# A change to a kernel

A Trainium2 kernel in raw Bass. Each change is traced through the code before it is run; then its result is given, and at the end why.

## The inputs

From the reference program:

~~~python
D_MODEL = 1024
BATCH = 1
SEQ = 256
DEPTH = 1
HEAD_DIM = 64
D_MIX = D_MODEL
MOBA_HEADS = (D_MIX // 2) // HEAD_DIM
NSA_HEADS = (D_MIX // 2) // HEAD_DIM
NSA_KV_GROUPS = 2
MOBA_BLOCK = 256
MOBA_TOPK = 3
MOBA_QCHUNK = 32
NSA_CMP_LEN = 32
NSA_CMP_STRIDE = 16
NSA_CMP_HIDDEN = 256
NSA_SLC_BLOCK = 64
NSA_SLC_TOPN = 16
NSA_WINDOW = 512
NSA_QCHUNK = 64
NSA_N_GATES = 3
REL_BUCKETS = 32
REL_MAX_EXACT = REL_BUCKETS // 2
REL_MAX_DIST = 128
N_BIAS_HEADS = MOBA_HEADS + NSA_HEADS
D_FF = 2816
RMS_EPS = 1e-6
PROJ_SIZES = (MOBA_HEADS * HEAD_DIM,) * 3 + (NSA_HEADS * HEAD_DIM,) + (NSA_KV_GROUPS * HEAD_DIM,) * 6 + (NSA_HEADS * NSA_N_GATES,)
D_IN_PROJ = sum(PROJ_SIZES)
PROJ_SPLITS = tuple(int(s) for s in np.cumsum(PROJ_SIZES)[:-1])
MIX_WIDTH = D_MODEL
PLE_DIM = 256
DA_WIDTH = MIX_WIDTH // 2
DA_HEADS = 4
DA_V_DIM = DA_WIDTH // DA_HEADS
DA_HEAD_DIM = DA_V_DIM // 2
ROT_DIM = DA_HEAD_DIM // 4
ROPE_THETA = 500000.0
Q_BLOCK = 128
HG_HEADS = 4
CHUNK = 64
def setup_inputs(seed=0):
    out = dict(first_inputs(seed))
    for name, value in second_inputs(seed + 1).items():
        if name != "x":
            out[name + "_2"] = value
    return out
def setup_inputs(seed=0):
    import zlib
    import numpy as np
    out = dict(_drawn_inputs(seed))
    spreads = {}
    factors = {'cmp_pos_k': 3.38,
     'lam_q1_2': 6.765,
     'lam_k1_2': 5.739,
     'lam_q2_2': 174.272,
     'hg_lb_gamma_2': 3.766,
     'hg_norm_g_2': 2.847,
     'ffn_conv_b_2': 6.377,
     'norm_ple_g_2': 21.254,
     'lam_k2_2': 64.0,
     'da_subln_g_2': 3.359,
     'norm_ffn_g_2': 2.862}
    for name, (base, spread) in spreads.items():
        noise = np.random.default_rng([zlib.crc32(name.encode()), seed]).standard_normal(out[name].shape)
        drawn = base * np.exp(spread * noise) if base else spread * noise
        out[name] = jnp.asarray(drawn.astype(out[name].dtype))
    for name, factor in factors.items():
        out[name] = (out[name] * factor).astype(out[name].dtype)
    return out
~~~

## The kernel

This version passes the check below. Parts that the changes do not touch are left out, as marked.

~~~python
import math
from contextlib import ExitStack
import numpy as np
import concourse.bass as bass
from concourse import mybir
F32 = mybir.dt.float32
F32R = mybir.dt.float32r
BF16 = mybir.dt.bfloat16
I32 = mybir.dt.int32
ALU = mybir.AluOpType
ACT = mybir.ActivationFunctionType
AX = mybir.AxisListType
P = 128
S = 256
M = S // P
D = 1024
KT = D // P
DFF = 2816
HID = 256
STEPS = DFF // HID
HD = 64
UNIT = 1024
RING = 6
# ... lines 24 to 27 left out
LAMBDA_INIT = 0.8 - 0.6
# ... lines 29 to 56 left out
C_ID = 0
C_LEVEL = C_ID + P
C_BUCKET = C_LEVEL + 7 * P
REV = 384
# ... lines 61 to 81 left out
def program(nc, t, out):
    ctx = ExitStack()
    with ctx:
# ... lines 85 to 87 left out
        def sem(name):
            if name not in sems:
                sems[name] = ctx.enter_context(nc.semaphore(name))
            return sems[name]
        raw = sb("w_raw", RING * UNIT)
        whi = sb("w_hi", RING * UNIT, F32R)
        wlo = sb("w_lo", RING * UNIT, F32R)
        x = sb("x", M * D)
        xg = sb("xg", KT * S)
        xhi = sb("x_hi", KT * S, F32R)
        xlo = sb("x_lo", KT * S, F32R)
        hhi = sb("h_hi", 2 * S, F32R)
        hlo = sb("h_lo", 2 * S, F32R)
        sg = sb("sg", 2 * HID)
        hb = sb("hb", M * 2 * HID)
        cv = sb("cv", 2 * S)
# ... lines 104 to 108 left out
        small = sb("small", 512)
        ARENA = 19800
        arena = sb("arena", ARENA)
        bank = [ctx.enter_context(nc.psum_tensor(f"bank{i}", [P, 512], F32)) for i in range(8)]
        def av(off, shape, p0=0, np_=P, tensor=arena, row=ARENA):
            n = 1
            for s_ in shape:
                n *= s_
            dims, step = [], n
            for s_ in shape:
                step //= s_
                dims.append([step, s_])
            return bass.AP(tensor=tensor[:].tensor, offset=p0 * row + off, ap=[[row, np_]] + dims)
        def raw_ap(tensor, row, off, dims, p0=0, np_=P):
            return bass.AP(tensor=tensor[:].tensor, offset=p0 * row + off, ap=[[row, np_]] + dims)
# ... lines 124 to 136 left out
        KC = a1.take(512)
        VC = a1.take(512)
# ... lines 139 to 144 left out
        EX = a1.take(2 * REV)
# ... lines 146 to 165 left out
        QT0 = a2.take(1024)
        AT = a2.take(2048)
        HV = a2.take(1024)
        HGS = a2.take(1024)
        DQT = a2.take(1024)
        DKT = a2.take(1024)
        DV = a2.take(1024)
        DE = a2.take(1024)
# ... lines 174 to 179 stand in the diff
        subln = hb[:, 768:896]
        posi = sb("posi", M, I32)
        SS, MS, RSTD = 0, 2, 4
        NM, DEN, RC, CF = 8, 160, 208, 256
        GATES = 32
        RST8, LB, OML, LBT, LAM, LAMT = 304, 308, 316, 324, 340, 344
        COS, SIN, TRIG = 352, 368, 384
# ... lines 187 to 190 left out
        def sm(off, n=1, p0=0, np_=P):
            return small[p0:p0 + np_, off:off + n]
        ident = con[:, C_ID:C_ID + P]
# ... lines 194 to 269 left out
        def _(sp):
# ... lines 271 to 301 left out
            def step(base, wg, wu, wd, i, first=False):
                for j in range(6):
                    slot = (base + 4 + j) % RING
                    if not first or 4 + j >= RING:
                        sp.wait_ge(sem("lo_done"), i * 6 - lo_shift(base) + (base + 4 + j - 6 - RING + 1))
                    if j < 4:
                        load_gu(slot, wg, wu, j, bass.ds(i * HID, HID))
                    else:
                        load_down(slot, wd, bass.ds(i * HID + (j - 4) * P - HID, P))
# ... lines 311 to 324 left out
            for base, name in ((U_CK, "cmp_w1_k"), (U_CV, "cmp_w1_v")):
# ... lines 326 to 328 left out
                for j in range(4):
                    room(base + j)
                    slot = (base + j) % RING
                    for b in range(2):
                        sp.dma_start(dst(slot)[:, b * 512:(b + 1) * 512].rearrange("p (k n) -> p k n", k=2),
                                     w1[:, 4 * j + 2 * b:4 * j + 2 * b + 2, :]).then_inc(sem(f"landed{slot}"), 16)
# ... lines 335 to 361 left out
        def _(pe):
            def three(out_, hi, lo, wh, wl, start, stop):
                pe.matmul(out_, hi, wh, start=start, stop=False)
                pe.matmul(out_, hi, wl, start=False, stop=False)
                return pe.matmul(out_, lo, wh, start=False, stop=stop)
            def xT(tensor, k, m):
                return tensor[:, k * S + m * P:k * S + (m + 1) * P]
            def k_unit(slot, j, banks, w=512, at=None):
                at = j if at is None else at
                wh = whi[:, slot * UNIT:(slot + 1) * UNIT].rearrange("p (k n) -> p k n", k=2)
                wl = wlo[:, slot * UNIT:(slot + 1) * UNIT].rearrange("p (k n) -> p k n", k=2)
                for m in range(M):
                    for kk in range(2):
                        k = 2 * at + kk
# ... lines 376 to 381 stand in the diff
                for kk in range(2):
                    k = 2 * at + kk
                    mm = three(bank[bank_][:, :], xT(xhi, k, m), xT(xlo, k, m), wh[:, kk, :], wl[:, kk, :],
                               first and kk == 0, last_k and kk == 1)
                if m == M - 1:
                    mm.then_inc(sem("w_used"), 1)
            def tile_passes(u, banks, w=512, ready=None, nrm=None, between=None):
                for m in range(M):
                    for j in range(4):
                        if ready is not None and j % 2 == 0:
                            pe.wait_ge(sem("xlo_done"), ready + 2 * m + j // 2 + 1)
                        if m == 0:
                            pe.wait_ge(*lo_ready(u + j + 1))
                        slot = (u + j) % RING
                        wh = whi[:, slot * UNIT:(slot + 1) * UNIT].rearrange("p (k n) -> p k n", k=2)
                        wl = wlo[:, slot * UNIT:(slot + 1) * UNIT].rearrange("p (k n) -> p k n", k=2)
                        for kk in range(2):
                            k = 2 * j + kk
                            last = three(bank[banks[m]][:, 0:w], xT(xhi, k, m), xT(xlo, k, m),
                                         wh[:, kk, 0:w], wl[:, kk, 0:w], (j, kk) == (0, 0), (j, kk) == (3, 1))
                        if m == M - 1:
                            last.then_inc(sem("w_used"), 1)
                        elif j == 3:
                            last.then_inc(sem("tile0_full"), 1)
                        if nrm is not None and (m, j) == (0, 0):
                            norm_chunk(nrm, 3)
                        if between:
                            between(m, j)
            def down_unit(slot, kt, first, stop=False):
                wh = whi[:, slot * UNIT:(slot + 1) * UNIT]
                wl = wlo[:, slot * UNIT:(slot + 1) * UNIT]
                for m in range(M):
                    for n in range(2):
                        a = slice(kt * S + m * P, kt * S + (m + 1) * P)
                        c = slice(n * 512, (n + 1) * 512)
                        mm = three(bank[2 + 2 * m + n][:, :], hhi[:, a], hlo[:, a], wh[:, c], wl[:, c],
                                   first, stop)
                mm.then_inc(sem("w_used"), 1)
# ... lines 420 to 433 stand in the diff
                        mm = three(bank[2 + ch][:, :], hhi[:, a], hlo[:, a], whi[:, o:o + 512],
                                   wlo[:, o:o + 512], False, b == 1)
                    if ch < 3:
                        mm.then_inc(sem("acc_full"), 1)
                    else:
                        mm.then_inc(sem("w_used"), 2)
                    if ch >= 1:
                        norm_chunk(nxt, ch - 1)
            def turn(conv):
                for g in range(2 if conv else 1):
                    for kt in range(2):
                        for m in range(M):
# ... lines 446 to 477 stand in the diff
                down(1, first=True)
                with pe.Fori(2, STEPS - 1) as i:
# ... lines 480 to 486 stand in the diff
                if n == 0:
                    pe.wait_ge(sem(f"x_in{c}"), 16)
                else:
                    pe.wait_ge(sem("nx_ready"), NX_BASE[n] + c + 1)
                if 4 * n + c >= 2:
                    pe.wait_ge(sem("xg_done"), 4 * n + c - 1)
                for k in range(4):
                    mm = pe.transpose(bank[6 + c % 2][:, k * P:(k + 1) * P],
                                      x[:, m * D + h * 512 + k * P:m * D + h * 512 + (k + 1) * P], ident)
                mm.then_inc(sem("nt_full"), 1)
            def kblock(u, banks, w=512, between=None, order=(0, 1, 2, 3)):
                for j in range(4):
                    pe.wait_ge(*lo_ready(u + j + 1))
                    k_unit((u + j) % RING, j, banks, w, order[j])
                    if between:
                        between(j)
            def tgroup(g, src):
# ... lines 504 to 514 left out
            def columns():
# ... lines 516 to 518 left out
                pe.transpose(bank[7][:, P:P + ROWS_B], rows_b, ident[0:ROWS_B, 0:ROWS_B]).then_inc(sem("cols_full"), 1)
# ... lines 520 to 528 left out
            pe.transpose(bank[4][:, 0:8], rows_a[0:8, :], ident[0:8, 0:8]).then_inc(sem("gain0_full"), 1)
# ... lines 530 to 553 left out
            for s_, base in ((0, U_CK), (1, U_CV)):
                pe.wait_ge(sem("z_done"), s_ + 1)
                for j in range(4):
                    u = base + j
                    pe.wait_ge(*lo_ready(u + 1))
                    for kk in range(4):
# ... lines 560 to 562 left out
                        last = three(bank[4 + s_][0:30, 0:256], hhi[:, zs], hlo[:, zs],
                                     whi[:, c:c + 256], wlo[:, c:c + 256], k == 0, k == 15)
                    last.then_inc(sem("w_used"), 1)
# ... lines 566 to 690 left out
                        mm.then_inc(sem("w_used"), 2)
# ... lines 692 to 737 left out
            def out_proj(base, nxt, order=(0, 1, 2, 3), halfway=None):
                kblock(base, (2, 4), between=halfway, order=order)
                def between(m, j):
# ... lines 741 to 744 left out
            def tgroup2(g, p):
# ... lines 746 to 748 left out
                for q in range(2):
                    for m in range(M):
                        src = av(STG2 + STG2_AT[p] * 1024 + m * 512 + (2 * (g % 2) + q) * P, [P])
# ... lines 752 to 886 left out
        def _(act):
            def split(v):
                if v >= UNITS:
                    return
                slot = v % RING
                act.wait_ge(sem(f"landed{slot}"), 32 * (v // RING + 1))
                if v >= RING:
                    act.wait_ge(sem("w_used"), v - RING + 1)
                act.activation(whi[:, slot * UNIT:(slot + 1) * UNIT], raw[:, slot * UNIT:(slot + 1) * UNIT],
                               ACT.Copy).then_inc(sem("hi_done"), 1)
            def split_step(base, i, j):
                v0 = base + 4 + j
                slot = v0 % RING
                act.wait_ge(sem(f"landed{slot}"), i * 32 + 32 * (v0 // RING + 1))
                act.wait_ge(sem("w_used"), i * 6 + (v0 - RING + 1))
                act.activation(whi[:, slot * UNIT:(slot + 1) * UNIT], raw[:, slot * UNIT:(slot + 1) * UNIT],
                               ACT.Copy).then_inc(sem("hi_done"), 1)
            def norm_hi(n, chunks=range(4)):
                for c in chunks:
                    act.wait_ge(sem("xg_done"), 4 * n + c + 1)
                    act.activation(chunk_T(xhi, c), chunk_T(xg, c), ACT.Copy).then_inc(sem("xhi_done"), 1)
            def squares(n, src, tiles=range(M)):
                for m in tiles:
                    if 2 * n + m:
                        act.wait_ge(sem("ss_done"), 2 * n + m)
                    act.activation(junk[:, :], src[:, m * D:(m + 1) * D], ACT.Square,
                                   accum_out=sm(SS + m)).then_inc(sem("ss_done"), 1)
            def roots(n):
                act.wait_ge(sem("ms_done"), 2 * n + 2)
                act.activation(sm(RSTD, 2), sm(MS, 2), ACT.Sqrt).then_inc(sem("rstd_done"), 1)
                act.wait_ge(sem("rstd_done"), n + 1)
            def stats(n, src):
                squares(n, src)
                roots(n)
            def norm_stats(n, st):
                norm_hi(n, (0, 1))
                squares(st, x, (0,))
                norm_hi(n, (2, 3))
# ... lines 925 to 967 stand in the diff
                    act.activation(hb[:, 0:512], bank[0][:, :], ACT.Copy, scale=sm(RSTD)).then_inc(sem("h_done"), 1)
                else:
                    act.activation(sg[:, 0:HID], bank[0][:, 0:HID], ACT.Silu, scale=sm(RSTD)).then_inc(sem("silu_done"), 1)
                split(base + RING)
                if not conv:
                    act.wait_ge(sem("w_used"), base + 4)
                    act.activation(sg[:, HID:2 * HID], bank[1][:, 0:HID], ACT.Silu,
                                   scale=sm(RSTD + 1)).then_inc(sem("silu_done"), 1)
                for j in range(1, 4):
                    split(base + j + RING)
                if f == 1:
# ... lines 979 to 1003 stand in the diff
                          ).then_inc(sem("gain0_in"), 16)
            for c in (2, 3):
                act.dma_start(x_chunk(c), x_rows(c)).then_inc(sem(f"x_in{c}"), 16)
            norm_hi(0, (0, 1))
# ... lines 1008 to 1024 left out
            def staged(p, u_end):
                if STG_FREE.get(p, 0):
                    act.wait_ge(sem("tg_full"), STG_FREE[p])
                act.wait_ge(sem("w_used"), u_end)
                r, b = sm(RSTD), bank[4 if p == 1 else 0]
                if p == 0:
                    act.activation(av(VW, [P]), b[:, 128:256], ACT.Copy, scale=r)
                    act.activation(sm(GATES, 24), b[:, 256:280], ACT.Copy, scale=r).then_inc(sem("gates_raw"), 1)
                    act.activation(av(STG, [2, 2, HD]), dup(b, 0, 2), ACT.Copy, scale=r).then_inc(sem("pj_done"), 1)
                elif p == 1:
                    act.activation(av(VS, [P]), b[:, 384:512], ACT.Copy, scale=r)
                    act.activation(av(STG, [6, 2, HD]), dup(b, 0, 6), ACT.Copy, scale=r).then_inc(sem("pj_done"), 1)
                elif p == 7:
                    act.activation(av(VA, [512]), b[:, :], ACT.Copy, scale=r).then_inc(sem("pj_done"), 1)
                else:
                    act.activation(av(STG, [512]), b[:, :], ACT.Copy, scale=r).then_inc(sem("pj_done"), 1)
            for p, u in ((0, U_KW), (1, U_KC), (2, U_QB)):
                for j in range(3):
                    split(u + j + RING)
                    if p == 2 and j == 2:
                        act.wait_ge(sem("zf_done"), 2)
                        act.activation(hhi[:, 0:480], av(Z, [480]), ACT.Copy).then_inc(sem("zhi_done"), 1)
# ... lines 1047 to 1057 left out
            for s_, u in ((0, U_CK), (1, U_CV)):
                for j in range(4):
                    split(u + j + RING)
                if s_ == 0:
                    act.wait_ge(sem("zf_done"), 4)
                    act.wait_ge(sem("w_used"), U_CK + 4)
                    act.activation(hhi[:, 0:480], av(Z + 480, [480]), ACT.Copy).then_inc(sem("zhi_done"), 1)
                    filler()
                    filler()
                act.wait_ge(sem("w_used"), u + 4)
# ... lines 1068 to 1086 left out
            def late_hi():
                for m in range(M):
                    act.wait_ge(sem("late_full"), m + 1)
                    act.activation(chunk_T(xhi, 2 * m + 1), bank4(2 + m), ACT.Copy).then_inc(sem("late_hi"), 1)
# ... lines 1091 to 1153 left out
                act.wait_ge(sem("w_used"), u_end)
# ... lines 1155 to 1223 left out
            act.activation(hhi[:, :], bank[0][:, :], ACT.Copy).then_inc(sem("phi_done"), 1)
# ... lines 1225 to 1230 left out
            def gate(n, m):
                act.activation(av(STG2 + 512 * (2 * n + m), [512]), bank[(0, 6)[n] + m][:, :], ACT.Sigmoid,
                               scale=sm(RSTD + m)).then_inc(sem("gate_done"), 1)
# ... lines 1234 to 1236 left out
            def last_root(m):
                act.wait_ge(sem("ms_done"), 14 + 2 * m + 2)
                act.activation(sm(RST8 + m), sm(MS + m), ACT.Sqrt).then_inc(sem("rstd_done"), 1)
            act.wait_ge(sem("w_used"), U_GATE + 4)
# ... lines 1241 to 1253 left out
            act.wait_ge(sem("w_used"), UNITS)
# ... lines 1255 to 1261 left out
        def _(dve):
# ... lines 1263 to 1269 left out
            def split_step(base, i, j):
                v0 = base + 4 + j
                s_ = slice((v0 % RING) * UNIT, (v0 % RING + 1) * UNIT)
                dve.wait_ge(sem("hi_done"), i * 6 + (v0 + 1))
                dve.tensor_tensor(wlo[:, s_], raw[:, s_], whi[:, s_].bitcast(F32), ALU.subtract
                                  ).then_inc(sem("lo_done"), 1)
            def scaled(n, gain, c):
                dve.wait_ge(sem("nt_full"), 4 * n + c + 1)
                g = cols_a[:, gain + 4 * (c % 2):gain + 4 * (c % 2) + 4].unsqueeze(2).to_broadcast([P, 4, P])
                dve.tensor_tensor(chunk_T(xg, c), bank4(6 + c % 2), g, ALU.mult).then_inc(sem("xg_done"), 1)
# ... lines 1280 to 1285 left out
            def rstd(n):
# ... lines 1287 to 1290 left out
                dve.wait_ge(sem("rstd_done"), n + 1)
            def out_proj(base, n, gain, st, first=0):
                update = add_proj(base)
                for j in range(first, 4):
# ... lines 1295 to 1303 left out
                scaled(n, gain, 3)
                split(base + 5 + RING)
                rstd(st)
                for j in (6, 7):
# ... lines 1308 to 1327 stand in the diff
                    w = cols_b[:, :].rearrange("p (j k) -> p j k", j=4)
                    src = w[:, :, 2 * i - 2:2 * i] if isinstance(i, int) else w[:, :, bass.ds(i * 2 - 2, 2)]
# ... lines 1330 to 1352 stand in the diff
                        conv_taps(i)
                        conv_mul(i)
# ... lines 1355 to 1395 stand in the diff
                    if c < 3:
                        dve.wait_ge(sem("acc_full"), 3 * f + c + 1)
                    else:
                        dve.wait_ge(sem("w_used"), base + 6 * STEPS)
# ... lines 1400 to 1402 left out
            def add_proj(base):
                def update(c):
                    if c == 1:
                        dve.wait_ge(sem("tile0_full"), TILE0_OUT[base])
                    else:
                        dve.wait_ge(sem("w_used"), base + 4 * (c % 2) + 4)
# ... lines 1409 to 1438 left out
            def small_values():
                dve.tensor_tensor(mx, g0[:, :, 0, :], g0[:, :, 1, :], ALU.max).then_inc(sem("lbs"), 1)
                chain("lbs", 1)
                for l in range(2):
                    dve.tensor_tensor(tmp[:, :, l, :], g0[:, :, l, :], mx, ALU.subtract).then_inc(
                        sem("lbs") if l == 0 else sem("pre_exp"), 1)
                dve.wait_ge(sem("lam_in"), 64)
# ... lines 1446 to 1449 left out
            def angles():
                dve.wait_ge(sem("con2_in"), 16)
                dve.wait_ge(sem("pos_in"), 16)
                ang, kk, rc, gt = (sm(TRIG + 16 * i, 16) for i in (0, 2, 1, 3))
# ... lines 1454 to 1458 left out
                dve.tensor_scalar(kk, ang, 1.0 / (2 * math.pi), ROUND, ALU.mult, ALU.add).then_inc(sem("trig"), 1)
                chain("trig", 3)
                dve.tensor_scalar(kk, kk, ROUND, None, ALU.subtract).then_inc(sem("trig"), 1)
                chain("trig", 4)
                for n, part in enumerate(TWO_PI):
                    dve.scalar_tensor_tensor(ang, kk, -part, ang, ALU.mult, ALU.add).then_inc(sem("trig"), 1)
# ... lines 1465 to 1495 left out
                dve.wait_ge(sem("w_used"), u_end)
# ... lines 1497 to 1512 left out
            def z(s_):
                dve.wait_ge(sem("tg_done"), 2 + s_)
                src = (KC, VC)[s_]
# ... lines 1516 to 1625 left out
            def o_out(a):
# ... lines 1627 to 1634 left out
                elif a < 16:
# ... lines 1636 to 1641 left out
                    for m in range(M):
                        o = xg[:, m * D + 512 + h * HD:m * D + 512 + (h + 1) * HD]
                        more = o if a % 2 else av(OC + 512 * m + h * HD, [HD])
                        last = dve.scalar_tensor_tensor(o, b[:, REV + m * HD:REV + (m + 1) * HD],
# ... lines 1646 to 1717 left out
                    dve.wait_ge(sem("w_used"), U_OUT1 + 8)
# ... lines 1719 to 1745 left out
                dve.wait_ge(sem("w_used"), U_IN2 + 4 * p + 4)
# ... lines 1747 to 1861 left out
                        dve.wait_ge(sem("vec_done"), 1)
# ... lines 1863 to 1917 left out
            dve.tensor_tensor(hlo[:, :], bank[0][:, :], hhi[:, :].bitcast(F32), ALU.subtract).then_inc(sem("plo_done"), 1)
# ... lines 1919 to 1938 left out
            def last_scale(m):
                dve.wait_ge(sem("rstd_done"), 7 + m + 1)
# ... lines 1941 to 1954 left out
        def _(pool):
            def lo(n):
                for c in range(4):
                    pool.wait_ge(sem("xhi_done"), 4 * n + c + 1)
                    pool.tensor_tensor(chunk_T(xlo, c), chunk_T(xg, c), chunk_T(xhi, c).bitcast(F32), ALU.subtract
                                       ).then_inc(sem("xlo_done"), 1)
            for to, r0, nr, src in row_loads:
                pool.dma_start(to[r0:r0 + nr, :], src).then_inc(sem("rows_in"), 16)
            lo(0)
            pool.dma_start(av(TABX, [16], 0, NB), t["rel_bias"]).then_inc(sem("tab_in"), 16)
            pool.dma_start(con[:, C_BUCKET:C_ALL], t["con"][:, C_BUCKET:C_ALL]).then_inc(sem("con2_in"), 16)
            pool.wait_ge(*lo_ready(14))
            w2k = t["cmp_w2_k"][0].rearrange("(t p) d -> p t d", p=P)
            for e in range(2):
                pool.dma_start(raw_ap(cv, 2 * S, e * HD, [[P, 2], [1, HD]]), w2k).then_inc(sem("w2_in"), 16)
            pool.dma_start(raw_ap(cv, 2 * S, 256, [[HD, 2], [1, HD]]), t["cmp_w2_v"][0].rearrange("(t p) d -> p t d", p=P)
                           ).then_inc(sem("w2_in"), 16)
            for i, name in enumerate(("lam_q1_2", "lam_k1_2", "lam_q2_2", "lam_k2_2")):
                pool.dma_start(lam_in[:, i * HD:(i + 1) * HD], t[name][0].partition_broadcast(P)).then_inc(sem("lam_in"), 16)
            for i, name in enumerate(("da_subln_g_2", "hg_norm_g_2")):
                pool.dma_start(hb[:, 768 + i * P:896 + i * P], t[name][0].partition_broadcast(P)).then_inc(sem("vec_in"), 16)
            with nc.allow_non_contiguous_dma(reason="256 positions"):
                pool.dma_start(posi[:, :], t["positions_2"].rearrange("b (m p) -> p (b m)", p=P)).then_inc(sem("pos_in"), 16)
            pool.dma_start(gainb[:, :], t["norm_final"].partition_broadcast(P)).then_inc(sem("gain_in"), 16)
            pool.dma_start(con[:, C_LEVEL:C_BUCKET], t["con"][:, C_LEVEL:C_BUCKET]).then_inc(sem("con3_in"), 16)
            pool.wait_ge(sem("vec_in"), 32)
            pool.tensor_scalar(subln, subln, 1.0 - LAMBDA_INIT, None, ALU.mult).then_inc(sem("vec_done"), 1)
            pool.wait_ge(sem("rev_done"), 1)
            pool.dma_start(scratch, av(SC, [REV], 0, 16)).then_inc(sem("rev_stored"), 16)
            pool.wait_ge(sem("rev_stored"), 16)
            for c in range(BIAS_LOADS):
                pool.wait_ge(*lo_ready(14 + 6 * c))
                pool.dma_start(av(BIAS + 2 * c * S, [2, S]),
                               bass.AP(tensor=scratch.tensor, offset=2 * c * REV, ap=[[1, P], [REV, 2], [1, S]])
                               ).then_inc(sem("bias_in"), 16)
            lo(1)
            for u in range(PL0, PL1):
                c = slice((u % RING) * UNIT, (u % RING + 1) * UNIT)
                pool.wait_ge(sem("hi_done"), u + 1)
                pool.tensor_tensor(wlo[:, c], raw[:, c], whi[:, c].bitcast(F32), ALU.subtract
                                   ).then_inc(sem("lo_pool"), 1)
            lo(2)
            lo(3)
            pool.wait_ge(sem("lb_done"), 1)
            for z in range(2):
                for g in range(2):
                    pool.wait_ge(sem(f"t2_done{g}"), 2 + z)
                    for q in range(2):
                        hd = 2 * g + q
                        o = av(HK + z * 1024 + hd * S, [S])
                        pool.tensor_scalar(o, o, sm(OML + 4 * z + hd), None, ALU.mult).then_inc(sem("k_done"), 1)
            pool.wait_ge(sem("k_done"), 8)
            pool.tensor_tensor(av(KSUM, [1024]), av(HK, [1024]), av(HK + 1024, [1024]), ALU.add).then_inc(sem("ksum_done"), 1)
            def rotate(n, p):
# ... lines 2009 to 2011 left out
                x1, x2 = (raw_ap(arena, ARENA, base + o, [[512, 2], [HD, 8], [1, 8]]) for o in (0, 8))
                c, s_ = (raw_ap(small, 512, o, [[8, 2], [0, 8], [1, 8]]) for o in (COS, SIN))
# ... lines 2014 to 2019 left out
                pool.tensor_tensor(x1, r[0], r[1], ALU.subtract).then_inc(sem("rot_done"), 1)
# ... lines 2021 to 2035 left out
            pool.wait_ge(sem("vec_in"), 32)
            for m in range(M):
                pool.wait_ge(sem("pk_done"), 11 + m)
                o = av(HGS + 512 * m, [4, P])
                pool.tensor_tensor(o, o, raw_ap(hb, 1024, 896, [[0, 4], [1, P]]), ALU.mult).then_inc(sem("hgs_done"), 1)
# ... lines 2041 to 2044 left out
            pool.dma_start(gainb[:, :], t["final_norm_g_2"].partition_broadcast(P)).then_inc(sem("gain_in"), 16)
# ... lines 2046 to 2054 left out
def kernel(**inputs):
# ... lines 2056 to 2064 left out
    t["con"] = nc.dram_tensor("in_constants", (P, C_ALL), F32, kind="ExternalInput").ap()
# ... lines 2066 to 2069 left out
~~~

## The check

Each version is built for the chip and then run in the instruction-level simulator with its race detector on. The run must end, and the outputs must be finite and agree with the reference within bounds. A version can fail by a data race, a semaphore race, a deadlock, NaN or inf, wrong values, a read of memory that it has not written, or a refusal by the build. The simulator fills memory that was never written with NaN and refuses most reads of bytes that still belong to an earlier tile.

## Change 1, to the kernel above

~~~diff
--- before.py
+++ after.py
@@ -174,6 +174,9 @@
         DW = a2.take(512)
         DWT = TA
         KSUM, ROT, PIN = DE, DW, STG2
+        RB = (EX, EX, QT0)
+        def row_scale(f):
+            return raw_ap(arena, ARENA, RB[f], [[0, 2], [1, S]])
         T_AT = {1: (arena, ARENA, TA), 2: (arena, ARENA, TB), 4: (cv, 2 * S, 0), 8: (sg, 2 * HID, 0),
                 16: (sg, 2 * HID, 256), 32: (sg, 2 * HID, 384), 64: (sg, 2 * HID, 448)}
         lam_in = hb[:, 256:512]
@@ -376,6 +379,19 @@
                         last = three(bank[banks[m]][:, 0:w], xT(xhi, k, m), xT(xlo, k, m),
                                      wh[:, kk, 0:w], wl[:, kk, 0:w], (j, kk) == (0, 0), (j, kk) == (3, 1))
                 last.then_inc(sem("w_used"), 1)
+            def turned_unit(slot, j):
+                wh = whi[:, slot * UNIT:(slot + 1) * UNIT].rearrange("p (k n) -> p k n", k=2)
+                wl = wlo[:, slot * UNIT:(slot + 1) * UNIT].rearrange("p (k n) -> p k n", k=2)
+                for kk in range(2):
+                    k = 2 * j + kk
+                    xh, xl = xhi[:, k * S:(k + 1) * S], xlo[:, k * S:(k + 1) * S]
+                    for blk in range(4):
+                        o = bank[blk // 2][:, (blk % 2) * S:(blk % 2 + 1) * S]
+                        c = slice(blk * P, (blk + 1) * P)
+                        pe.matmul(o, wh[:, kk, c], xh, start=(j, kk, blk % 2) == (0, 0, 0), stop=False)
+                        pe.matmul(o, wh[:, kk, c], xl, start=False, stop=False)
+                        mm = pe.matmul(o, wl[:, kk, c], xh, start=False, stop=(j, kk, blk % 2) == (3, 1, 1))
+                mm.then_inc(sem("w_used"), 1)
             def half_unit(slot, bank_, m, first, last_k, at):
                 wh = whi[:, slot * UNIT:(slot + 1) * UNIT].rearrange("p (k n) -> p k n", k=2)
                 wl = wlo[:, slot * UNIT:(slot + 1) * UNIT].rearrange("p (k n) -> p k n", k=2)
@@ -420,14 +436,11 @@
             def down_last(f, base, nxt):
                 u = base + 6 * STEPS - 2
                 pe.wait_ge(*lo_ready(u + 2))
-                if f < 2:
-                    pe.wait_ge(sem("hlo_half"), f + 1)
-                else:
-                    pe.wait_ge(sem("hlo_done"), STEPS * (f + 1))
+                pe.wait_ge(sem("hlo_half"), f + 1)
                 for ch in range(4):
                     m, n = divmod(ch, 2)
                     for b in range(2):
-                        if f < 2 and (ch, b) == (0, 1):
+                        if (ch, b) == (0, 1):
                             pe.wait_ge(sem("hlo_done"), STEPS * (f + 1))
                         o = ((u + b) % RING) * UNIT + n * 512
                         a = slice(b * S + m * P, b * S + (m + 1) * P)
@@ -446,32 +459,38 @@
                             src = hb[:, m * 512 + g * HID + kt * P:m * 512 + g * HID + (kt + 1) * P]
                             mm = pe.transpose(bank[6 + g][:, kt * S + m * P:kt * S + (m + 1) * P], src, ident)
                 mm.then_inc(sem("t_full"), 1)
+            def row_turn(f):
+                pe.wait_ge(sem("xg_done"), 4 * (0, 2, 4)[f] + 4)
+                pe.wait_ge(sem("rstd_done"), (1, 3, 6)[f])
+                for m in range(M):
+                    mm = pe.transpose(bank[7][:, m * P:(m + 1) * P], raw_ap(small, 512, RSTD + m, [[0, P]]), ident)
+                mm.then_inc(sem("row_full"), 1)
             def ffn(f, base, conv=False):
                 n0 = STEPS * f
                 def gate_up(i, between=None):
+                    first = isinstance(i, int) and i == 1
                     for j in range(4):
                         pe.wait_ge(sem("lo_done"), i * 6 - lo_shift(base) + (base + 4 + j - 6 + 1))
                         if j == 0:
                             pe.wait_ge(sem("h_done"), i * 2 + 2 * n0)
-                        k_unit((base + 4 + j) % RING, j, (0, 1))
-                        if j == 0:
-                            if not (isinstance(i, int) and i == 1 and f == 0):
-                                pe.wait_ge(sem("hlo_done"), i + (n0 - 1))
+                        turned_unit((base + 4 + j) % RING, j)
+                        if j == 0 and first:
+                            if f > 0:
+                                pe.wait_ge(sem("hlo_done"), n0)
                             turn(conv)
                         if j == 1 and between:
                             between()
-                def down(i, first=False, last=False):
+                def down(i, first=False):
                     for b in range(2):
                         if b == 0:
                             pe.wait_ge(sem("hlo_done"), i + n0)
-                        if last and b == (0 if conv else 1):
-                            pe.wait_ge(sem("h_done"), 2 * n0 + 2 * STEPS)
-                            turn(conv)
                         pe.wait_ge(sem("lo_done"), i * 6 - lo_shift(base) + (base + 4 + 4 + b - 6 + 1))
                         down_unit((base + 8 + b) % RING, b, first and b == 0)
                 if f > 0:
                     pe.wait_ge(sem("h_done"), 2 * n0)
-                tile_passes(base, (0, 1), ready=(0, 8, 16)[f], nrm=(None, 2, 4)[f])
+                tile_passes(base, (0, 1), ready=(0, 8, 16)[f], nrm=(None, 2, 4)[f],
+                            between=lambda m, j: row_turn(f) if (m, j) == (1, 1) else None)
+                pe.wait_ge(sem("row_done"), f + 1)
                 if f == 0:
                     columns()
                 gate_up(1, bias_rows if f == 0 else None)
@@ -480,7 +499,7 @@
                     gate_up(i)
                     down(i)
                 gate_up(STEPS - 1)
-                down(STEPS - 1, last=True)
+                down(STEPS - 1)
                 down_last(f, base, (1, 3, 5)[f])
             def norm_chunk(n, c):
                 m, h = divmod(c, 2)
@@ -925,43 +944,62 @@
                 squares(st, x, (1,))
             def ffn(f, base, conv=False):
                 n0 = STEPS * f
-                def halves(i):
-                    act.wait_ge(sem("w_used"), i * 6 + (base + 2))
-                    if conv:
-                        act.activation(hb[:, 0:512], bank[0][:, :], ACT.Copy, scale=sm(RSTD)).then_inc(sem("h_done"), 1)
-                        return
-                    for m in range(M):
-                        act.activation(sg[:, m * HID:(m + 1) * HID], bank[m][:, 0:HID], ACT.Silu,
-                                       scale=sm(RSTD + m)).then_inc(sem("silu_done"), 1)
+                def silu(i):
+                    act.wait_ge(sem("h_done"), i * 2 + (2 * n0 + 1))
+                    act.activation(sg[:, :], hb[:, 0:512], ACT.Silu).then_inc(sem("silu_done"), 1)
+                def first_hi():
+                    act.wait_ge(sem("t_full"), f + 1)
+                    act.activation(hhi[:, :], bank[6][:, :], ACT.Copy).then_inc(sem("hhi_done"), 1)
                 def h_hi(i):
-                    act.wait_ge(sem("t_full"), i + n0)
-                    act.activation(hhi[:, :], bank[6][:, :], ACT.Copy).then_inc(sem("hhi_done"), 1)
+                    act.wait_ge(sem("w_used"), i * 6 + (base - 2))
+                    act.wait_ge(sem("h_ready"), i + ((STEPS - 1) * f - 1))
+                    act.activation(hhi[:, :], hb[:, 0:512], ACT.Copy).then_inc(sem("hhi_done"), 1)
                 def conv_mid(i):
-                    act.wait_ge(sem("t_full"), i + n0)
+                    if isinstance(i, int) and i == 1:
+                        act.wait_ge(sem("t_full"), f + 1)
+                        src = bank[6]
+                    else:
+                        act.wait_ge(sem("h_done"), i * 2 + 2 * n0)
+                        src = hb
                     act.wait_ge(sem("cw_done"), i + 0)
                     for b in range(2):
-                        act.activation(cv[:, b * S:(b + 1) * S], bank[6][:, b * S:(b + 1) * S], ACT.Identity,
+                        act.activation(cv[:, b * S:(b + 1) * S], src[:, b * S:(b + 1) * S], ACT.Identity,
                                        scale=sm(CW + 2 + b), bias=sm(CW + 6 + b)).then_inc(sem("mid_done"), 1)
                 def conv_gelu(i):
                     act.wait_ge(sem("taps_done"), i * 4)
                     act.activation(sg[:, :], cv[:, :], ACT.Gelu).then_inc(sem("gelu_done"), 1)
                 def conv_hi(i):
+                    if not (isinstance(i, int) and i == 1):
+                        act.wait_ge(sem("w_used"), i * 6 + (base - 2))
                     act.wait_ge(sem("hm_done"), i + 0)
                     act.activation(hhi[:, :], cv[:, :], ACT.Copy).then_inc(sem("hhi_done"), 1)
+                def last_hi(src, ready, count):
+                    for kt in range(2):
+                        act.wait_ge(sem("w_used"), base + 6 * STEPS - 3 + kt)
+                        act.wait_ge(ready, count)
+                        act.activation(hhi[:, kt * S:(kt + 1) * S], src[:, kt * S:(kt + 1) * S], ACT.Copy
+                                       ).then_inc(sem("hhi_done" if kt else "hhi_half"), 1)
                 def step(i):
-                    split_step(base, i, 0)
+                    first = isinstance(i, int) and i == 1
                     if conv:
+                        split_step(base, i, 0)
                         conv_mid(i)
                         conv_gelu(i)
                         split_step(base, i, 1)
                         conv_hi(i)
                         split_step(base, i, 2)
+                    elif first:
+                        split_step(base, i, 0)
+                        first_hi()
+                        split_step(base, i, 1)
+                        split_step(base, i, 2)
                     else:
                         h_hi(i)
-                        split_step(base, i, 1)
-                        split_step(base, i, 2)
-                    halves(i)
-                    for j in range(3, 4 if isinstance(i, int) else 6):
+                        for j in range(3):
+                            split_step(base, i, j)
+                    if not conv:
+                        silu(i)
+                    for j in range(3, 4 if isinstance(i, int) and not first else 6):
                         split_step(base, i, j)
                 act.wait_ge(sem("tile0_full"), TILE0_FFN[f])
                 if conv:
@@ -979,25 +1017,19 @@
                     act.wait_ge(sem("trig"), 11)
                     act.activation(sm(SIN, 16), sm(TRIG, 16), ACT.Sin).then_inc(sem("trig_done"), 1)
                     act.activation(sm(COS, 16), sm(TRIG + 16, 16), ACT.Sin).then_inc(sem("trig_done"), 1)
-                with act.Fori(1, STEPS - 1) as i:
+                step(1)
+                with act.Fori(2, STEPS - 1) as i:
                     step(i)
                 step(STEPS - 1)
                 if conv:
                     conv_mid(STEPS)
+                    conv_gelu(STEPS)
+                    last_hi(cv, sem("hm_done"), STEPS)
                     split_step(base, STEPS - 1, 4)
-                    conv_gelu(STEPS)
-                    act.wait_ge(sem("w_used"), base + 6 * STEPS - 2)
-                    conv_hi(STEPS)
                     split_step(base, STEPS - 1, 5)
                     return
                 split_step(base, STEPS - 1, 4)
-                act.wait_ge(sem("t_full"), n0 + STEPS)
-                for kt in range(2):
-                    if kt:
-                        act.wait_ge(sem("w_used"), base + 6 * STEPS - 2)
-                        act.wait_ge(sem("hlo_half"), f + 1)
-                    act.activation(hhi[:, kt * S:(kt + 1) * S], bank[6][:, kt * S:(kt + 1) * S], ACT.Copy
-                                   ).then_inc(sem("hhi_done" if kt else "hhi_half"), 1)
+                last_hi(hb, sem("h_ready"), (STEPS - 1) * (f + 1))
                 split_step(base, STEPS - 1, 5)
             act.dma_start(con[:, C_ID:C_ID + P], t["con"][:, C_ID:C_ID + P]).then_inc(sem("con_in"), 16)
             act.dma_start(rows_a[0:8, :], t["norm_ffn1"].rearrange("a (k p) -> (a k) p", p=P)
@@ -1308,20 +1340,37 @@
                     split(base + j + RING)
             def ffn(f, base, conv=False):
                 n0 = STEPS * f
-                def halves(i, tiles=range(M)):
+                def first_halves(m):
                     if conv:
-                        dve.wait_ge(sem("w_used"), base + 4 if isinstance(i, int) and i == 0 else i * 6 + (base + 2))
-                        dve.tensor_scalar(hb[:, 512:1024], bank[1][:, :], sm(RSTD + 1), None, ALU.mult
+                        if m:
+                            dve.wait_ge(sem("w_used"), base + 4)
+                            dve.tensor_scalar(hb[:, 512:1024], bank[1][:, :], sm(RSTD + 1), None, ALU.mult
+                                              ).then_inc(sem("h_done"), 1)
+                        return
+                    dve.wait_ge(sem("silu_done"), (STEPS + 1) * f + m + 1)
+                    dve.scalar_tensor_tensor(hb[:, m * 512:m * 512 + HID], bank[m][:, HID:2 * HID],
+                                             sm(RSTD + m), sg[:, m * HID:(m + 1) * HID],
+                                             ALU.mult, ALU.mult).then_inc(sem("h_done"), 1)
+                def row_copy():
+                    dve.wait_ge(sem("row_full"), f + 1)
+                    dve.tensor_copy(av(RB[f], [S]), bank[7][:, 0:S]).then_inc(sem("row_done"), 1)
+                def scaled_halves(i):
+                    dve.wait_ge(sem("w_used"), i * 6 + (base + 2))
+                    for b in range(2):
+                        dve.tensor_tensor(hb[:, b * 512:(b + 1) * 512].rearrange("p (k n) -> p k n", k=2),
+                                          bank[b][:, :].rearrange("p (k n) -> p k n", k=2), row_scale(f), ALU.mult
                                           ).then_inc(sem("h_done"), 1)
-                        return
-                    for m in tiles:
-                        dve.wait_ge(sem("silu_done"), i * 2 + (2 * n0 + m + 1))
-                        dve.scalar_tensor_tensor(hb[:, m * 512:m * 512 + HID], bank[m][:, HID:2 * HID],
-                                                 sm(RSTD + m), sg[:, m * HID:(m + 1) * HID],
-                                                 ALU.mult, ALU.mult).then_inc(sem("h_done"), 1)
+                def product(i):
+                    dve.wait_ge(sem("silu_done"), i + ((STEPS + 1) * f + 2))
+                    dve.wait_ge(sem("h_done"), i * 2 + (2 * n0 + 2))
+                    dve.tensor_tensor(hb[:, 0:512], sg[:, :], hb[:, 512:1024], ALU.mult).then_inc(sem("h_ready"), 1)
+                def first_lo():
+                    dve.wait_ge(sem("hhi_done"), n0 + 1)
+                    dve.tensor_tensor(hlo[:, :], bank[6][:, :], hhi[:, :].bitcast(F32), ALU.subtract
+                                      ).then_inc(sem("hlo_done"), 1)
                 def h_lo(i):
                     dve.wait_ge(sem("hhi_done"), i + n0)
-                    dve.tensor_tensor(hlo[:, :], bank[6][:, :], hhi[:, :].bitcast(F32), ALU.subtract
+                    dve.tensor_tensor(hlo[:, :], hb[:, 0:512], hhi[:, :].bitcast(F32), ALU.subtract
                                       ).then_inc(sem("hlo_done"), 1)
                 def conv_weights(i):
                     dve.wait_ge(sem("hlo_done"), i + (n0 - 1))
@@ -1330,23 +1379,32 @@
                     dve.tensor_scalar(raw_ap(small, 512, CW, [[2, 4], [1, 2]]), src, 1.0, None, ALU.mult
                                       ).then_inc(sem("cw_done"), 1)
                 def conv_taps(i):
+                    gate = bank[6] if isinstance(i, int) and i == 1 else hb
                     dve.wait_ge(sem("mid_done"), i * 2)
                     for tap, dst, src in ((0, 1, 0), (2, 0, 1)):
                         for b in range(2):
                             if tap:
                                 dve.wait_ge(sem("taps_done"), i * 4 - 3 + b)
                             o = cv[:, b * S + dst:b * S + dst + S - 1]
-                            dve.scalar_tensor_tensor(o, bank[6][:, b * S + src:b * S + src + S - 1],
+                            dve.scalar_tensor_tensor(o, gate[:, b * S + src:b * S + src + S - 1],
                                                      sm(CW + 2 * tap + b), o, ALU.mult, ALU.add
                                                      ).then_inc(sem("taps_done"), 1)
                 def conv_mul(i):
+                    up = bank[7][:, :] if isinstance(i, int) and i == 1 else hb[:, 512:1024]
                     dve.wait_ge(sem("gelu_done"), i + 0)
-                    dve.tensor_tensor(cv[:, :], sg[:, :], bank[7][:, :], ALU.mult).then_inc(sem("hm_done"), 1)
+                    dve.tensor_tensor(cv[:, :], sg[:, :], up, ALU.mult).then_inc(sem("hm_done"), 1)
                 def conv_lo(i):
                     dve.wait_ge(sem("hhi_done"), i + n0)
                     dve.tensor_tensor(hlo[:, :], cv[:, :], hhi[:, :].bitcast(F32), ALU.subtract
                                       ).then_inc(sem("hlo_done"), 1)
+                def last_lo(src):
+                    for kt in range(2):
+                        c = slice(kt * S, (kt + 1) * S)
+                        dve.wait_ge(sem("hhi_done" if kt else "hhi_half"), n0 + STEPS if kt else f + 1)
+                        dve.tensor_tensor(hlo[:, c], src[:, c], hhi[:, c].bitcast(F32), ALU.subtract
+                                          ).then_inc(sem("hlo_done" if kt else "hlo_half"), 1)
                 def step(i):
+                    first = isinstance(i, int) and i == 1
                     if conv:
                         conv_weights(i)
                         split_step(base, i, 0)
@@ -1355,41 +1413,45 @@
                         split_step(base, i, 1)
                         conv_lo(i)
                         split_step(base, i, 2)
-                    else:
+                    elif first:
                         split_step(base, i, 0)
-                        h_lo(i)
+                        first_lo()
                         split_step(base, i, 1)
                         split_step(base, i, 2)
-                    halves(i)
-                    for j in range(3, 4 if isinstance(i, int) else 6):
+                    else:
+                        h_lo(i)
+                        for j in range(3):
+                            split_step(base, i, j)
+                    scaled_halves(i)
+                    if not conv:
+                        product(i)
+                    for j in range(3, 4 if isinstance(i, int) and not first else 6):
                         split_step(base, i, j)
                 if not conv:
-                    halves(0, (0,))
+                    first_halves(0)
                 split(base + RING)
-                halves(0, (1,))
+                row_copy()
+                first_halves(1)
                 for j in range(1, 4):
                     split(base + j + RING)
                 if f == 0:
                     columns()
                 if f == 1:
                     angles()
-                with dve.Fori(1, STEPS - 1) as i:
+                step(1)
+                with dve.Fori(2, STEPS - 1) as i:
                     step(i)
                 step(STEPS - 1)
                 if conv:
                     conv_weights(STEPS)
                     conv_taps(STEPS)
+                    conv_mul(STEPS)
+                    last_lo(cv)
                     split_step(base, STEPS - 1, 4)
-                    conv_mul(STEPS)
-                    conv_lo(STEPS)
                     split_step(base, STEPS - 1, 5)
                     return
                 split_step(base, STEPS - 1, 4)
-                for kt in range(2):
-                    dve.wait_ge(sem("hhi_done" if kt else "hhi_half"), n0 + STEPS if kt else f + 1)
-                    dve.tensor_tensor(hlo[:, kt * S:(kt + 1) * S], bank[6][:, kt * S:(kt + 1) * S],
-                                      hhi[:, kt * S:(kt + 1) * S].bitcast(F32), ALU.subtract
-                                      ).then_inc(sem("hlo_done" if kt else "hlo_half"), 1)
+                last_lo(hb)
                 split_step(base, STEPS - 1, 5)
             def add_ffn(f, base, half=0.5):
                 def update(c):
~~~

### Trace

1. The diff, in its order.
   - Layout: adds `RB = (EX, EX, QT0)` and `row_scale(f)`, a row of 256 values in the arena.
   - PE: adds `turned_unit` (banks 0 and 1, weights stationary); `down_last` always waits on `hlo_half`; adds `row_turn` (bank 7, `row_full`). `gate_up` uses `turned_unit`, and `turn` runs only in the first trip. `ffn` waits on `row_done`, and `down` loses its final `turn`.
   - ACT: `silu` over `hb[:, 0:512]`, `first_hi`, `h_hi` from `hb`, `conv_mid` from `hb`, `last_hi`. Trip 1 is peeled off the loop.
   - DVE: `first_halves`, `row_copy`, `scaled_halves` (writes all of `hb`), `product` (`h_ready`), `first_lo`, `h_lo` from `hb`, gate and up read from `hb`, `last_lo`. Trip 1 is peeled here too.

2. `turned_unit`, flags. Bank 0 takes blk 0 at columns 0:256 and blk 1 at 256:512; bank 1 takes blk 2 and 3. `start` is true only at j=0, kk=0 for blk 0 and blk 2. The PSUM page of the Trainium skill says that such a start clears the bits of the whole 2 KiB bank in the written quadrants, and that a later matmul without it overwrites where bits are clear. blk 1 and 3 therefore overwrite on first touch, then accumulate. The terms wh·xh, wh·xl and wl·xh are the same three products as in `three`. This closes.

3. Counts for f=0, taking base=0. `tile_passes` leaves `w_used`=4 and `gate_up(1)` leaves 8. `scaled_halves(1)` waits for 1*6+2=8. `down(1)` gives 10 and `gate_up(2)` gives 14, which is what `scaled_halves(2)` waits for. `h_hi(2)` waits for 12-2=10, after `down(1)`, and for `h_ready` 2+0-1=1, from `product(1)`. `gate_up(2)` waits for `h_done` 4: two from `first_halves` and two from `scaled_halves(1)`. In a middle trip, i=5, `h_hi` waits for 28: 4 + 4 trips of 6. In the last trip, i=10, `scaled_halves` waits for 62=4+9*6+4. `last_hi` waits for 63 and 64, the two units of `down(10)`. No cycle appears.

4. `silu_done`: two first halves and ten trips make 12 = STEPS+1 per ffn. `product(i)` waits for i+2 at f=0, so 3 at i=1. `h_ready` rises 10 per ffn and the final wait is (STEPS-1)*(f+1)=10. `hhi_done` gains 1 from `first_hi`, 9 from `h_hi(2..10)` and 1 from `last_hi`, total 11 = STEPS. `hlo_done` matches. The counts close.

5. Does `product` overwrite `hb[:, 0:512]` while ACT reads it? It waits on `silu_done`, so the Silu is finished. The next `scaled_halves` overwrites `hb` only after `h_lo(i)` waited on `hhi_done`, so the ACT copy is finished. The chain among DVE and ACT closes. `first_halves` data are read by `turn` before `t_full`, and `first_lo` stands behind that before `scaled_halves(1)`.

6. Who else owns `hb`? Two printed names lie in it: `lam_in = hb[:, 256:512]` and `subln = hb[:, 768:896]`. Pool also fills `hb[:, 768 + i * P:896 + i * P]`, so 768:1024. The old non-conv ffn wrote `hb[:, m * 512:m * 512 + HID]`, thus 0:256 and 512:768 only. Its `turn(False)` read the same ranges. Columns 256:512 and 768:1024 were never touched by a non-conv ffn.
   The new `scaled_halves` writes `hb[:, b * 512:(b + 1) * 512]` for b=0 and 1, which is 0:1024, in every trip, and `product` writes 0:512. Both overlap the Pool-owned columns.

7. When do the Pool transfers run? Pool waits `*lo_ready(14)` and then issues the `w2_in`, `lam_in` and `vec_in` transfers. The body of `lo_ready` is left out; its uses, such as `lo_ready(u + j + 1)`, give a count of units split. Unit 13 is split at i=1, j=3 (6+4+3). In the new code that is in peeled `step(1)`, after `scaled_halves(1)`. Trips 2 to 10 of ffn 0 follow, each writing all of `hb`.
   Is there a wait that holds Pool until the ffn is done? Between `lo_ready(14)` and these transfers no other wait is printed. Is there a DVE wait on `lam_in` or `vec_in` before `scaled_halves`? None is in the ffn code; `dve.wait_ge(sem("lam_in"), 64)` stands in `small_values`, outside the trip. Nothing orders the DMA write of `hb[:, 256:512]` with the DVE writes in `scaled_halves(2)` and `product(2)`, nor with ACT's read in `silu(2)`.

8. The same holds for `pool.tensor_scalar(subln, ...)`: it reads and writes 768:896 after `vec_in` reaches 32, while DVE writes 768:1024 and reads it in `product`. `hg_norm_g_2` at 896:1024 is read much later by Pool for `hgs_done`, with values already overwritten by ffn 0 and ffn 1. So even with lucky timing the lambda vectors, subln and the norm gain would be lost, giving wrong values afterwards.

9. `RB[0] = EX`. `EX` is arena space whose other users are in left-out lines, and `bias_rows` runs between units of `gate_up(1)`, so sharing there cannot be settled from the printed lines. `row_turn` writes bank 7 after `xg_done` 4, when the norm transposes have been read. `columns` on PE runs after `row_done`, so its bank 7 write follows the DVE copy. The zero-step stationary operand reads `small` after `rstd_done`. These close.

10. Weighing: semaphore counts and PSUM flags hold. The fault is the widened use of `hb` in non-conv ffns over columns that Pool fills by DMA from the second trip of ffn 0 on. It is unordered on every schedule and is met first as conflicting accesses, well before the damaged vectors reach an output. The forecast is a data race in SBUF, with wrong values as the consequence behind it.

Verdict before the run: it fails with a data race (chance of passing: 5 in 100).

### Result

The version failed with a data race.

~~~text
RaceCondition: Single-core race (core 0)
READ(hb) without proper synchronization with prior op WRITE(hb) that updates lam_in to 16, but this READ only waited on lam_in >= 0. The prior op is SDMA packets on SWDGE queue 0 (qPoolDynamic) engines 0,1,2,3,4,5,6,7,8,9,10,11,12,13,14,15 (#16 on engine 0).
Prior Instruction I-6807 :  PL DMACopy out=[dt.float32@hb_set+256:[[1024, 128], [1, 64]]] in=[dt.float32@in_lam_q1_2_set:[[0, 128], [1, 64]]] queue=qPoolDynamic mode=Copy oob_is_err=True cce_op=AluOpType.bypass single_packet=False ant_dge_precooked=False  update:S[lam_in]+=16
Current Instruction I-4333 : ACT Activation wait:S[h_ready]>=R[Activation_tmp_4330] out=[dt.float32r@h_hi_set:[[512, 128], [1, 512]]] in=[dt.float32@hb_set:[[1024, 128], [1, 512]], 0, 1, 0] func=ActivationFunctionType.Copy  update:S[hhi_done]++1
~~~

## Trying a fix

Steps 6 to 8 found this fault. The current ACT Activation is `h_hi`, reading all 512 columns from hb+0. The prior DMACopy wrote `lam_q1_2` at hb+256, and the read waited on lam_in >= 0. Both vector loads and `subln` need storage that no ffn still writes.

~~~diff
--- before.py
+++ after.py
@@ -180,5 +180,5 @@
         T_AT = {1: (arena, ARENA, TA), 2: (arena, ARENA, TB), 4: (cv, 2 * S, 0), 8: (sg, 2 * HID, 0),
                 16: (sg, 2 * HID, 256), 32: (sg, 2 * HID, 384), 64: (sg, 2 * HID, 448)}
-        lam_in = hb[:, 256:512]
+        lam_in = con[:, C_BUCKET:C_BUCKET + 256]
         subln = hb[:, 768:896]
         posi = sb("posi", M, I32)
@@ -2032,17 +2032,13 @@
             pool.dma_start(raw_ap(cv, 2 * S, 256, [[HD, 2], [1, HD]]), t["cmp_w2_v"][0].rearrange("(t p) d -> p t d", p=P)
                            ).then_inc(sem("w2_in"), 16)
-            for i, name in enumerate(("lam_q1_2", "lam_k1_2", "lam_q2_2", "lam_k2_2")):
-                pool.dma_start(lam_in[:, i * HD:(i + 1) * HD], t[name][0].partition_broadcast(P)).then_inc(sem("lam_in"), 16)
-            for i, name in enumerate(("da_subln_g_2", "hg_norm_g_2")):
-                pool.dma_start(hb[:, 768 + i * P:896 + i * P], t[name][0].partition_broadcast(P)).then_inc(sem("vec_in"), 16)
             with nc.allow_non_contiguous_dma(reason="256 positions"):
                 pool.dma_start(posi[:, :], t["positions_2"].rearrange("b (m p) -> p (b m)", p=P)).then_inc(sem("pos_in"), 16)
             pool.dma_start(gainb[:, :], t["norm_final"].partition_broadcast(P)).then_inc(sem("gain_in"), 16)
             pool.dma_start(con[:, C_LEVEL:C_BUCKET], t["con"][:, C_LEVEL:C_BUCKET]).then_inc(sem("con3_in"), 16)
-            pool.wait_ge(sem("vec_in"), 32)
-            pool.tensor_scalar(subln, subln, 1.0 - LAMBDA_INIT, None, ALU.mult).then_inc(sem("vec_done"), 1)
             pool.wait_ge(sem("rev_done"), 1)
             pool.dma_start(scratch, av(SC, [REV], 0, 16)).then_inc(sem("rev_stored"), 16)
             pool.wait_ge(sem("rev_stored"), 16)
+            for i, name in enumerate(("lam_q1_2", "lam_k1_2", "lam_q2_2", "lam_k2_2")):
+                pool.dma_start(lam_in[:, i * HD:(i + 1) * HD], t[name][0].partition_broadcast(P)).then_inc(sem("lam_in"), 16)
             for c in range(BIAS_LOADS):
                 pool.wait_ge(*lo_ready(14 + 6 * c))
@@ -2057,5 +2053,10 @@
                                    ).then_inc(sem("lo_pool"), 1)
             lo(2)
+            pool.wait_ge(sem("hlo_done"), 2 * STEPS)
+            for i, name in enumerate(("da_subln_g_2", "hg_norm_g_2")):
+                pool.dma_start(hb[:, 768 + i * P:896 + i * P], t[name][0].partition_broadcast(P)).then_inc(sem("vec_in"), 16)
             lo(3)
+            pool.wait_ge(sem("vec_in"), 32)
+            pool.tensor_scalar(subln, subln, 1.0 - LAMBDA_INIT, None, ALU.mult).then_inc(sem("vec_done"), 1)
             pool.wait_ge(sem("lb_done"), 1)
             for z in range(2):
~~~

The lambda vectors leave `hb` for the bucket columns of `con`, likely dead after `rev_done`. The gain vectors load after `hlo_done` reaches 22, when both non-conv ffns have finished with `hb`, and before norm 3 needs Pool. No space is added. The main risks are the left-out layout and readers of `con`, a left-out `vec_done` wait that comes earlier than expected, and a hidden clash at `EX`. Together these leave a moderate chance of passing. Chance of passing: 62 in 100.

The patched version failed with a data race.

~~~text
RaceCondition: Single-core race (core 0)
WRITE(hb) without proper synchronization with prior op READ(hb) which is DVE instruction #37, but this WRITE is only synchronized with DVE instructions through #34.
Prior Instruction I-5463 : DVE TensorTensor wait:S[hhi_done]>=R[DVE_DVE_ffn_fori_5457_i_snap_5460] out=[dt.float32r@h_lo_set:[[512, 128], [1, 512]]] in=[dt.float32@hb_set:[[1024, 128], [1, 512]], dt.float32@h_hi_set:[[512, 128], [1, 512]]] op=AluOpType.subtract  update:S[hlo_done]++1
Current Instruction I-5481 : DVE TensorTensor wait:S[w_used]>=R[DVE_tmp_5478] out=[dt.float32@hb_set:[[1024, 128], [1, 512]]] in=[dt.float32@bank0_set:[[512, 128], [1, 512]], dt.float32@arena_set+13056:[[19800, 128], [0, 2], [1, 256]]] op=AluOpType.mult  update:S[h_done]++1
~~~

### A second try, on top of the first

The first fault no longer shows; a second one that it hid now does. In I-5463, `h_lo` reads `hb[:, 0:512]` as DVE #37. I-5481, the b=0 write of `scaled_halves`, overwrites those columns while synchronized with DVE only through #34. Its `w_used` wait follows PE work that needs older results only. Step 5 of the trace saw the ACT copy finished through `hhi_done`, but the DVE's own subtract starts after that wait, and queue order does not finish it. The change brought this in when `h_lo` moved from bank 6 to `hb`. The repair is to make DVE wait for its own `hlo_done` at i + n0. Trip 1 reads bank 6 in `first_lo`, and the conv readers are covered through `gelu_done`, `hm_done` and `hhi_done`, so only the branch with `h_lo` needs it.

~~~diff
--- before.py
+++ after.py
@@ -1423,4 +1423,5 @@
                         for j in range(3):
                             split_step(base, i, j)
+                        dve.wait_ge(sem("hlo_done"), i + n0)
                     scaled_halves(i)
                     if not conv:
~~~

By `h_lo(i)`, `hlo_done` stands at n0 + i: one from `first_lo` and one per later trip. The wait can therefore always be met and orders the read before both `scaled_halves` and `product`. No count changes and no cycle is added. What remains is unseen: `EX` and `QT0` as rows, readers of the `con` columns, and the places of the `lam_in` and `vec_done` waits. These may hide another fault. Chance of passing: 66 in 100.

The patched version passed the check.

The run confirms both patches together, in the simulator and not on a chip; neither hunk is proven alone. They cure both faults: the vectors no longer meet an ffn's use of their columns, and `h_lo` finishes before its columns are rewritten. The loads are held back: lambda loads wait for `rev_stored`, gain loads for both ffns. That `con` columns are free was a guess at left-out lines.

## Why change 1 failed

Rule, from the overview page of the Trainium skill: engines run in parallel, so two accesses to the same memory, at least one of them a write, need an order made by semaphores. Before the change no semaphore was needed here: a non-conv ffn used only columns 0:256 and 512:768 of `hb`, disjoint from the columns that Pool loads.

Second rule: for compute instructions of the Vector engine, the check does not take queue order as proof that an earlier instruction of the same engine has finished. The Vector engine page gives the measured case of a read after a write. Here it is a write after a read, and the check asks for a semaphore there too. Before the change DVE's subtract read `bank[6]`, so its later writes to `hb` could not meet that read. Afterwards both use `hb[:, 0:512]`, and DVE's wait on the subtract's own increment of `hlo_done` shows that it has finished.

A chip would be harmed by the first fault (not run): the DMA can replace hidden values before `h_hi` reads them, or `hb` writes can destroy the loaded vectors. For the second fault no harm on a chip is shown: `h_lo` and `scaled_halves` are on one in-order queue with three `split_step` subtracts between them, so the added wait may only satisfy the check.

The trace in hindsight. The forecast of a data race was right, and steps 6 and 7 decided it. Step 7 named `silu(2)` and the DVE writes as partners; the first message names `h_hi` on the same columns.

Step 5 is false where it says that the chain among DVE and ACT closes. `hhi_done` covers the ACT copy, but nothing covered DVE's own read in `h_lo`, as the second run showed.

Step 8 is false in "even with lucky timing the lambda vectors, subln and the norm gain would be lost". A lambda load landing after ffn 0 would survive it. For the `vec_in` columns the claim holds, since Pool waits for 32 before `lo(1)` and ffn 1 overwrites them.

Step 7 relied on the unprinted `lo_ready`. Step 9 left `EX` open; the patched version leaves it alone and passes. The counts in steps 3 and 4 recompute.

To carry over. When a change widens the columns that a shared scratch tensor uses, list every other name and DMA on those columns, such as `lam_in` and `subln` here, and find the semaphore that orders each with the new reads and writes. Include the reads and writes of the same engine, such as `h_lo` before `scaled_halves`.
